# A change to a kernel

A Trainium2 kernel in raw Bass. Each change is traced through the code before it is run; then its result is given, and at the end why.

## The inputs

From the reference program:

~~~python
D_MODEL = 1024
BATCH = 1
SEQ = 256
DEPTH = 2
ATTN_HEADS = 8
ATTN_HEAD_DIM = 64
ATTN_V_DIM = 2 * ATTN_HEAD_DIM
ATTN_WIDTH = ATTN_HEADS * ATTN_V_DIM
Q_BLOCK = 128
NUM_BUCKETS = 32
MAX_DISTANCE = 128
SSM_INNER = 2 * D_MODEL
SSM_HEAD_DIM = 64
SSM_HEADS = SSM_INNER // SSM_HEAD_DIM
SSM_GROUPS = 4
SSM_STATE = 128
SSM_CONV = 5
SSM_CHUNK = 128
SSM_CONV_CH = SSM_INNER + 2 * SSM_GROUPS * SSM_STATE
MOE_GROUPS = 4
MOE_EXPERTS_PER_GROUP = 8
MOE_EXPERTS = MOE_GROUPS * MOE_EXPERTS_PER_GROUP
MOE_TOPK = 2
MOE_FF = 512
MOE_BLOCK = 128
Q_COLS = ATTN_HEADS * 2 * ATTN_HEAD_DIM
K_COLS = ATTN_HEADS * 2 * ATTN_HEAD_DIM
V_COLS = ATTN_WIDTH
Z_COLS = SSM_INNER
XBC_COLS = SSM_CONV_CH
DT_COLS = 2 * SSM_HEADS
GATE_COLS = D_MODEL
SPLITS = list(np.cumsum([Q_COLS, K_COLS, V_COLS, Z_COLS, XBC_COLS, DT_COLS, GATE_COLS]))
IN_COLS = Q_COLS + K_COLS + V_COLS + Z_COLS + XBC_COLS + DT_COLS + 2 * GATE_COLS
RMS_EPS = 1e-6
_drawn_inputs = setup_inputs
def setup_inputs(seed: int = 0) -> dict:
    key = jax.random.key(seed)
    ks = jax.random.split(key, 26)
    f32 = jnp.float32
    L = DEPTH
    def nrm(k, shape, scale):
        return jax.random.normal(k, shape, f32) * scale
    dt0 = jnp.exp(jax.random.uniform(ks[9], (L, 2, SSM_HEADS), f32, math.log(1e-3), math.log(1e-1)))
    return {
        "x": nrm(ks[0], (BATCH, SEQ, D_MODEL), 1.0),
        "norm1_g": 1.0 + nrm(ks[1], (L, D_MODEL), 0.02),
        "w_in": nrm(ks[2], (L, D_MODEL, IN_COLS), D_MODEL ** -0.5),
        "qk_norm_g": 1.0 + nrm(ks[3], (L, 2, ATTN_HEAD_DIM), 0.02),
        "lambda_qk": nrm(ks[4], (L, 4, ATTN_HEAD_DIM), 0.1),
        "attn_head_norm_g": 1.0 + nrm(ks[5], (L, ATTN_V_DIM), 0.02),
        "rel_bias": nrm(ks[6], (NUM_BUCKETS, ATTN_HEADS), 0.5),
        "conv_w": nrm(ks[7], (L, SSM_CONV, SSM_CONV_CH), SSM_CONV ** -0.5),
        "conv_b": nrm(ks[8], (L, SSM_CONV_CH), 0.02),
        "dt_bias": dt0 + jnp.log(-jnp.expm1(-dt0)),
        "a_log": jnp.log(jax.random.uniform(ks[10], (L, 2, SSM_HEADS), f32, 1.0, 16.0)),
        "d_skip": 1.0 + nrm(ks[11], (L, SSM_HEADS), 0.1),
        "ssm_norm_g": 1.0 + nrm(ks[12], (L, SSM_INNER), 0.02),
        "w_attn_out": nrm(ks[13], (L, ATTN_WIDTH, D_MODEL), ATTN_WIDTH ** -0.5),
        "w_ssm_out": nrm(ks[14], (L, SSM_INNER, D_MODEL), SSM_INNER ** -0.5),
        "w_out": nrm(ks[15], (L, D_MODEL, D_MODEL), D_MODEL ** -0.5),
        "norm2_g": 1.0 + nrm(ks[16], (L, D_MODEL), 0.02),
        "w_router_group": nrm(ks[17], (L, D_MODEL, MOE_GROUPS), D_MODEL ** -0.5),
        "b_router_group": nrm(ks[18], (L, MOE_GROUPS), 0.01),
        "w_router_expert": nrm(ks[19], (L, D_MODEL, MOE_EXPERTS), D_MODEL ** -0.5),
        "b_router_expert": nrm(ks[20], (L, MOE_EXPERTS), 0.01),
        "w_exp_gate": nrm(ks[21], (L, MOE_EXPERTS, D_MODEL, MOE_FF), D_MODEL ** -0.5),
        "w_exp_up": nrm(ks[22], (L, MOE_EXPERTS, D_MODEL, MOE_FF), D_MODEL ** -0.5),
        "w_exp_down": nrm(ks[23], (L, MOE_EXPERTS, MOE_FF, D_MODEL), MOE_FF ** -0.5),
    }
def setup_inputs(seed=0):
    import zlib
    import numpy as np
    out = dict(_drawn_inputs(seed))
    spreads = {}
    factors = {'b_router_group': 3.927}
    for name, (base, spread) in spreads.items():
        noise = np.random.default_rng([zlib.crc32(name.encode()), seed]).standard_normal(out[name].shape)
        drawn = base * np.exp(spread * noise) if base else spread * noise
        out[name] = jnp.asarray(drawn.astype(out[name].dtype))
    for name, factor in factors.items():
        out[name] = (out[name] * factor).astype(out[name].dtype)
    return out
~~~

## The kernel

This version passes the check below. Parts that the changes do not touch are left out, as marked.

~~~python
from contextlib import ExitStack
import numpy as np
import concourse.bass as bass
from concourse import mybir
F32 = mybir.dt.float32
F32R = mybir.dt.float32r
BF16 = mybir.dt.bfloat16
I32 = mybir.dt.int32
ALU = mybir.AluOpType
ACT = mybir.ActivationFunctionType
AX = mybir.AxisListType.X
P = 128
D = 1024
DEPTH = 2
TT = 2
KD = D // P
# ... lines 17 to 20 left out
INNER = 2 * D
# ... lines 22 to 40 left out
FB = XB + 6
CHUNKS = 8
HIGHS = 4
# ... lines 44 to 54 left out
REST = (FB + 3) * CHUNKS
# ... lines 56 to 180 left out
class Phase:
    def __init__(self, layer, unit=None, group=None):
        self.layer, self.unit, self.group = layer, unit, group
        self.made = {}
    def plan(self, key):
        return (MIX_PLAN if self.unit is None else UNIT_PLAN)[key]
class Signal:
    def __init__(self, sem, mixer, unit, step=1, credit=0):
        self.sem, self.mixer, self.unit, self.step, self.credit = sem, mixer, unit, step, credit
    def at(self, ph, k):
        v = k * self.step + self.credit
        if ph.unit is not None:
            return self.sem, v + ph.unit * (self.unit * self.step)
        return self.sem, v + ph.layer * (self.mixer * self.step)
    def up(self, ph):
        ph.made[self] = ph.made.get(self, 0) + 1
        return self.sem, self.step
    def made(self, ph):
        return self.at(ph, ph.made[self])
def encoder(nc, x, columns, shared, w_router, w_dt, w_mix, rel_bias, w_exp_gate, w_exp_up, w_exp_down, out):
# ... lines 201 to 204 left out
    with ExitStack() as ctx:
# ... lines 206 to 241 left out
        high = view(slot_at[3] + 2048, HIGHS, COLS, dt=F32R)
        Z = view(slot_at[4], TT, INNER)
# ... lines 244 to 257 left out
        S = view(r_q, TT, PER_GROUP * CAP, dt=F32R)
# ... lines 259 to 276 left out
        junk = view(r_v, 2 * D)
# ... lines 278 to 304 left out
        lamc = sb("lamc", [P, 2, DEPTH])
# ... lines 306 to 309 left out
        vcols = [sb(f"vcol{i}", [P, R1 + R2]) for i in range(DEPTH)]
# ... lines 311 to 318 left out
        small = sb("small", [P, 48])
# ... lines 320 to 345 left out
        def in_layers(name, *how, **more):
            return [sig(f"{name}_{i}", *how, **more) for i in range(DEPTH)]
# ... lines 348 to 364 left out
        sumsq = sig("sumsq", 3 * 2 + 8 + 1 + 2, 0)
        rs_in = sig("rs_in", 8, 0)
# ... lines 367 to 372 left out
        shifted = [once(f"shifted_{i}") for i in range(DEPTH)]
# ... lines 374 to 389 left out
        z_done = sig("z_done", 8, 0)
# ... lines 391 to 414 left out
        def fill(ph, *key):
            bank, n = ph.plan(key)
            sem_ = fills(ph)[bank].up(ph)
            assert ph.made[fills(ph)[bank]] == n, key
# ... lines 419 to 451 left out
        def highs(chunk):
            h = high[:, chunk % HIGHS, :]
            return h.rearrange("p (k c) -> p k c", k=4) if XB <= chunk // CHUNKS < FB else h
        def chunk_free(ph, chunk):
            use = CHUNK_USE[chunk - HIGHS]
# ... lines 457 to 459 left out
        def check_made(ph, signals):
            for name, s in signals.items():
                want = s.mixer if ph.unit is None else s.unit
                assert ph.made.get(s, 0) == want, (name, ph.made.get(s, 0), want)
        block = ctx.enter_context(nc.Block())
        @block.sync
        def _(sp):
# ... lines 467 to 479 left out
                    sp.dma_start(dst, src).then_inc(*small_in.up(ph))
                sp.dma_start(dtw[:, :, :].rearrange("p k c -> p (k c)"), lr(w_dt).rearrange("a p c -> p (a c)")
                             ).then_inc(*dtw_in.up(ph))
            def layer(l, last):
                ph = Phase(l)
                def lr(a):
                    return a[ds(l, 1)]
                blocks = [w_mix[ds(l * BLOCKS + b, 1)].rearrange("a p f -> p (a f)") for b in range(BLOCKS)]
                def load(j, kind, e):
                    n, slot = expert_block(j, kind, e)
                    src = (w_exp_gate, w_exp_up, w_exp_down)[kind][ds(l * EXPERTS + 2 * j + e, 1)]
                    to = (slot4 if kind == 2 else slot8)[slot]
                    sp.dma_start(to.rearrange("p k f -> p (k f)"), src.rearrange("a p f -> p (a f)")
                                 ).then_inc(*loaded[slot].up(ph))
                def load_part(n, part, parts, signal=None):
                    slot, width = ORDER[n % SLOTS], SLOT // parts
                    cols = slice(part * width, (part + 1) * width)
                    src = (w_exp_gate, w_exp_up, w_exp_down)[n % 6 // 2][ds(l * EXPERTS + 2 * (n // 6) + n % 2, 1)]
                    to = (slot4 if n % 6 // 2 == 2 else slot8)[slot]
                    sp.dma_start(to.rearrange("p k f -> p (k f)")[:, cols], src.rearrange("a p f -> p (a f)")[:, cols]
                                 ).then_inc(*(signal or loaded[slot]).up(ph))
                def used(n):
                    j, kind = n // 6, n % 6 // 2
                    return full(ph, *(("g", j), ("u", j), ("y2", j, 1))[kind])
                for i, src in enumerate(blocks):
                    if i < RING:
                        sp.wait_ge(*filled[0 if i else 1].at(ph, 0))
                    else:
                        sp.wait_ge(*full(ph, *BLOCK_USE[i - RING]))
                    sp.dma_start(slot8[i % RING].rearrange("p k c -> p (k c)"), src).then_inc(*loaded[i % RING].up(ph))
                    if l == 0 and i == RING - 1:
                        vectors(0, ph)
                    if i == RING + 1:
                        sp.wait_ge(*filled[4].at(ph, 0))
                        sp.wait_ge(s_skew, 16)
                        sp.dma_start(BT, bass.AP(table_dram.tensor, 0, [[1, P], [WIN, HEADS], [1, 384]])
                                     ).then_inc(*bt_in.up(ph))
                    if i == FB + 7:
                        sp.wait_ge(*full(ph, "mT", XT - 1))
                        load(0, 0, 0)
                    if i == FB + 11:
                        sp.wait_ge(*full(ph, "ws", 1, 1))
                        load(0, 0, 1)
                        load(0, 2, 0)
                sp.wait_ge(*full(ph, "wa", 1, 1))
                load(0, 1, 0)
                sp.wait_ge(*full(ph, "wo", 0, 1))
                load(0, 1, 1)
                sp.wait_ge(*full(ph, "wo", 1, 1))
                load(0, 2, 1)
                load(1, 0, 0)
                load(1, 0, 1)
                sp.wait_ge(*full(ph, "lgT"))
                load(1, 1, 0)
                for part in range(4):
                    sp.wait_ge(*(quarter_used.at(ph, part + 1) if part < 3 else full(ph, "g", 0)))
                    for n in (SLOTS, SLOTS + 1):
                        load_part(n, part, 4)
                for part in range(2):
                    sp.wait_ge(*(full(ph, "u", 0) if part else quarter_used.at(ph, 4)))
                    for n in (SLOTS + 2, SLOTS + 3):
                        load_part(n, part, 2)
                for n in range(SLOTS + 4, 6 * ALL_PAIRS - 4):
                    sp.wait_ge(*used(n - SLOTS))
                    load(n // 6, n % 6 // 2, n % 2)
                    if n == 2 * SLOTS:
                        sp.wait_ge(*flag_ready.at(ph, 1))
                        sp.sem_inc(s_anchor, 1)
                        over = sp.value_load(flag[0:1, 0:1], min_val=0, max_val=1)
                        if not last:
                            channel_vectors(l + 1, Phase(l + 1))
                            vectors(l + 1, Phase(l + 1))
                for kind in (1, 2):
                    first = 6 * (ALL_PAIRS - 1) + 2 * kind
                    for n in (first, first + 1):
                        sp.wait_ge(*used(n - SLOTS))
                    for part in range(QUARTERS):
                        for n in (first, first + 1):
# ... lines 558 to 570 left out
            def up(ph, j, s):
                sp.dma_start(slot8[s].rearrange("p k f -> p (k f)"), w_exp_up[expert(ph, j, s)].rearrange("a p f -> p (a f)")
                             ).then_inc(*over_loaded[ph.layer][s].up(ph))
# ... lines 574 to 590 left out
            for l in range(DEPTH):
                layer(l, l == DEPTH - 1)
            rows = out.rearrange("b (t p) d -> p (b t) d", p=P)
            for t in range(TT):
                for n in range(2):
                    cols = slice(n * COLS, (n + 1) * COLS)
                    sp.wait_ge(*out_of(Phase(DEPTH - 1), "s", ALL_PAIRS - 1, t, n))
# ... lines 598 to 600 left out
        def _(pe):
            for b in range(8):
                pe.sem_inc(filled[b].sem, 1)
                for i in range(DEPTH):
# ... lines 605 to 608 left out
            pe.matmul(PS[0:HEADS, 7, :], rel[:, :], oh.rearrange("p a b -> p (a b)"),
                      start=True, stop=True).then_inc(s_tab, 1)
            def keep_busy(count):
                for _ in range(count):
                    pe.matmul(PS[:, 3, :], identb[:, :], maskb[:, 0:1, :].to_broadcast([P, 4, P]),
                              start=True, stop=True, skip_group_check=True)
            def transpose2(ph, src, key):
                pe.wait_ge(*free(ph, *key))
                for t in range(TT):
                    ins = pe.transpose(bank(ph, *key)[:, t * P:(t + 1) * P], src(t), ident[:, :])
                ins.then_inc(*fill(ph, *key))
            def part_product(ph, keys, chunk, k, last, xh, xl):
                if k == 0:
                    for key in keys:
                        pe.wait_ge(*free(ph, *key))
                pe.wait_ge(*low_ready.at(ph, chunk + 1))
                for t, key in enumerate(keys):
                    ts = slice(t * P, (t + 1) * P)
                    o = bank(ph, *key)
                    pe.matmul(o, xh[:, k, ts], highs(chunk), start=(k == 0), stop=False)
                    pe.matmul(o, xh[:, k, ts], weights(low8, chunk), start=False, stop=False)
                    ins = pe.matmul(o, xl[:, k, ts], highs(chunk), start=False, stop=(k == last))
                    if k == last:
                        ins.then_inc(*fill(ph, *key))
                if k < last:
                    ins.then_inc(*chunk_used.up(ph))
            def product(ph, keys, first, blocks, xh, xl, ahead=None, behind=None):
                last = blocks * CHUNKS - 1
                for k in range(blocks * CHUNKS):
                    if ahead:
                        ahead(k)
                    part_product(ph, keys, first * CHUNKS + k, k, last, xh, xl)
                    if behind:
                        behind(k)
            def layer(l):
                ph = Phase(l)
# ... lines 645 to 650 stand in the diff
                def first_block(k):
                    if k < KD // 2:
                        row_turn(k + KD // 2)
                for k in range(KD // 2):
                    row_turn(k)
                def qk_transpose(b):
                    for t in range(TT):
                        pe.wait_ge(*out_of(ph, "p", b, t))
                        pe.wait_ge(*free(ph, "qkT", b, t))
                        for h in range(4):
                            ins = pe.transpose(bank(ph, "qkT", b, t)[:, h * P:(h + 1) * P],
                                               qkn[:, t, h * P:(h + 1) * P], ident[:, :])
                        ins.then_inc(*fill(ph, "qkT", b, t))
                for b in range(PB):
# ... lines 665 to 671 stand in the diff
                        pe.wait_ge(*free(ph, "dtT"))
                        o = bank(ph, "dtT")[0:2 * SSM_HEADS, 0:TT * P]
                        for k in range(KD):
                            pe.matmul(o, dtwh[:, k, :], hTh[:, k, :], start=(k == 0), stop=False)
# ... lines 676 to 681 stand in the diff
                        for t in range(TT):
                            ins = pe.matmul(PS[:, 4, t * 64:(t + 1) * 64], dts[:, t * P:(t + 1) * P], ident[0:64, 0:64],
                                            start=True, stop=True)
                        ins.then_inc(*fill(ph, "dt"))
                    if b == 5:
                        pe.wait_ge(*a_ready.at(ph, 1))
                        pe.wait_ge(*free(ph, "ac"))
                        for t in range(TT):
                            for d in range(2):
                                pe.matmul(PS[:, 5, t * P + d * 32:t * P + (d + 1) * 32], tri[:, d, :],
                                          av[:, t, d * 32:(d + 1) * 32], start=True, stop=True)
                            ins = pe.matmul(PS[:, 5, t * P + 64:t * P + 128], ones[:, :], av[:, t, :],
                                            start=True, stop=True)
                        ins.then_inc(*fill(ph, "ac"))
                    if b == 7:
                        pe.wait_ge(*parts_ready.at(ph, 1))
                        pe.wait_ge(*free(ph, "cum"))
                        for c in range(TT):
                            for d in range(2):
                                n = (2 * c + d) * P
                                ins = pe.matmul(PS[0:3 * SSM_HEADS, 6, n:n + P],
                                                parts[:, c, d].rearrange("p s h -> p (s h)"), identb[:, :],
                                                start=True, stop=True)
                        ins.then_inc(*fill(ph, "cum"))
                for c in range(CT + 3):
                    if c < CT:
                        pe.wait_ge(*free(ph, "x", c))
                        o = bank(ph, "x", c)[:, 0:TT * P]
                        for half in range(2):
                            chunk = XB * CHUNKS + 2 * c + half
                            pe.wait_ge(*low_ready.at(ph, chunk + 1))
                            wh, wl = highs(chunk), weights(low8, chunk)
                            for i in range(4):
                                k = 4 * half + i
                                pe.matmul(o, wh[:, i, :], hTh[:, k, :], start=(k == 0), stop=False)
# ... lines 717 to 762 left out
                def next_gate(k):
                    part_product(ph, [("ga", 1, t) for t in range(TT)], REST + k, k, CHUNKS - 1, hTh, hTl)
# ... lines 765 to 830 left out
                pe.wait_ge(*z_done.at(ph, UNITS_SCAN))
                def scan_transposes(c):
                    for k in (2 * c, 2 * c + 1):
                        transpose2(ph, lambda t: Z[:, t, k * P:(k + 1) * P], ("mT", k))
# ... lines 835 to 858 left out
                    for t in range(TT):
                        pe.wait_ge(*out_of(ph, "wo", k // 4, t))
                    transpose2(ph, lambda t: X[:, t, k * P:(k + 1) * P], ("h2", k))
                def logits(k):
                    if k == 0:
                        pe.wait_ge(*free(ph, "lgT"))
                    pe.wait_ge(*out_of(ph, "h2", k))
                    return pe.matmul(bank(ph, "lgT")[0:36, 0:TT * P], wr[:, k, :], hT[:, k, :],
                                     start=(k == 0), stop=(k == KD - 1))
                def first_rows(k):
                    if 1 <= k <= 4:
                        row_transposes(k - 1)
                    elif k in (5, 6):
                        for i in (2 * (k - 5), 2 * (k - 5) + 1):
                            logits(i)
                product(ph, both("wo", 1), FB + 12, 1, mgTh, mgTl, behind=first_rows)
                for k in range(KD // 2, KD):
                    row_transposes(k)
                for k in range(KD // 2, KD):
                    ins = logits(k)
                ins.then_inc(*fill(ph, "lgT"))
                pe.wait_ge(*out_of(ph, "lgT"))
                pe.wait_ge(*free(ph, "lg"))
                for t in range(TT):
                    ins = pe.matmul(PS[:, 0, t * 36:(t + 1) * 36], lgs[:, t * P:(t + 1) * P], ident[0:36, 0:36],
                                    start=True, stop=True)
                ins.then_inc(*fill(ph, "lg"))
                keep_busy(20)
                pe.wait_ge(*mask_ready.at(ph, 1))
                pe.wait_ge(*free(ph, "rank"))
                msk = maskh
                pe.matmul(PS[:, 1, 0:32], tris[:, :], msk[:, 0, :], start=True, stop=True)
                pe.matmul(PS[:, 1, 32:64], tris[:, :], msk[:, 1, :], start=True, stop=False)
                pe.matmul(PS[:, 1, 32:64], onesb[:, :], msk[:, 0, :], start=False, stop=True)
                pe.matmul(PS[:, 1, 64:96], onesb[:, :], msk[:, 0, :], start=True, stop=False)
                pe.matmul(PS[:, 1, 64:96], onesb[:, :], msk[:, 1, :], start=False, stop=True
# ... lines 895 to 902 stand in the diff
                    with pe.Fori(1, PASSES) as b:
                        with pe.Fori(0, GROUPS) as g:
                            unit(Phase(l, (b - 1) * GROUPS + g, g))
                    all_passed(pe, over_drained[l], Phase(l, UNITS - 1))
            def scatter(ph, j, t):
                for n in range(2):
                    pe.wait_ge(*out_of(ph, "y2", j, n))
                    pe.wait_ge(*out_of(ph, "G", j))
                    pe.wait_ge(*free(ph, "s", j, t, n))
                    o, pick_t = bank(ph, "s", j, t, n), Gm[:, t * P:(t + 1) * P]
                    pe.matmul(o, pick_t, yeh[:, n, :], start=True, stop=False)
                    pe.matmul(o, pick_t, yel[:, n, :], start=False, stop=True
                              ).then_inc(*fill(ph, "s", j, t, n))
            def first_pass(ph):
                def gather(h, i):
                    key = ("xg", h, i)
                    if i == 0:
                        pe.wait_ge(*S_ready.at(ph, h + 1))
                    pe.wait_ge(*free(ph, *key))
                    for k in (2 * i, 2 * i + 1):
                        for t in range(TT):
                            for part in (XNh, XNl):
                                ins = pe.matmul(bank(ph, *key)[:, (k % 2) * HALF:(k % 2 + 1) * HALF],
                                                part[:, t, k * P:(k + 1) * P], S2[h % 2][:, t, :],
                                                start=(t == 0 and part is XNh), stop=(t == TT - 1 and part is XNl))
                    ins.then_inc(*fill(ph, *key))
                def first_gather(i, t, part):
                    for k in (2 * i, 2 * i + 1):
                        ins = pe.matmul(bank(ph, "xg", 0, i)[:, (k % 2) * HALF:(k % 2 + 1) * HALF],
                                        part[:, t, k * P:(k + 1) * P], S2[0][:, t, :],
                                        start=(part is XNh and t == 0 and k % 2 == 0),
                                        stop=(part is XNl and t == TT - 1), skip_group_check=True)
                    return ins
                pe.wait_ge(*xnh_ready.at(ph, 1))
                pe.wait_ge(*S_ready.at(ph, 1))
# ... lines 938 to 1072 left out
            for l in range(DEPTH):
                layer(l)
        @block.scalar
        def _(act):
            def scaled(ph, dst, key, col):
                act.wait_ge(*full(ph, *key))
                nc.scalar.activation(dst, bank(ph, *key)[:, 0:dst.shape[-1]], ACT.Copy,
                                     scale=vcols[ph.layer][:, col:col + 1]).then_inc(*drain(ph, *key))
            def cast(ph, first, count):
                for chunk in range(first, first + count):
                    b, c = divmod(chunk, CHUNKS)
                    if c == 0:
                        act.wait_ge(*loaded[b % RING].at(ph, b // RING + 1))
                    if chunk >= HIGHS:
                        act.wait_ge(*chunk_free(ph, chunk))
                    nc.scalar.activation(highs(chunk), weights(slot8, chunk), ACT.Copy).then_inc(*high_ready.up(ph))
            def high_of(ph, dst, key, scale=None):
                act.wait_ge(*full(ph, *key))
                nc.scalar.activation(dst, bank(ph, *key)[:, 0:TT * P], ACT.Copy,
                                     **({} if scale is None else {"scale": scale})).then_inc(*tile_high.up(ph))
            def layer(l):
                ph = Phase(l)
                vcol = vcols[l]
                if l == 0:
                    act.wait_ge(s_x, 16)
                for t in range(TT):
                    if l:
                        for n in range(2):
                            act.wait_ge(*out_of(Phase(l - 1), "s", ALL_PAIRS - 1, t, n))
                    nc.scalar.activation(sq[:, t * D:(t + 1) * D], X[:, t, :], ACT.Square,
                                         accum_out=small[:, t:t + 1]).then_inc(*sumsq.up(ph))
                if l == 0:
                    act.wait_ge(s_tab, 1)
                    nc.scalar.activation(rtab.rearrange("p a b -> p (a b)"), PS[0:HEADS, 7, :], ACT.Copy
                                         ).then_inc(s_tabc, 1)
                cast(ph, 0, HIGHS)
# ... lines 1109 to 1114 stand in the diff
                        act.wait_ge(*full(ph, "qkT", b, t))
                        nc.scalar.activation(dst[:, 4 * (b % 2):4 * (b % 2) + 4, t * P:(t + 1) * P],
# ... lines 1117 to 1123 stand in the diff
                    if b == 1:
                        act.wait_ge(*dtw_in.at(ph, 1))
                        nc.scalar.activation(dtwh.rearrange("p k h -> p (k h)"), dtw.rearrange("p k h -> p (k h)"),
                                             ACT.Copy).then_inc(*dtwh_ready.up(ph))
                    if b == 3:
                        act.wait_ge(*full(ph, "dtT"))
                        nc.scalar.activation(dts, bank(ph, "dtT")[0:2 * SSM_HEADS, 0:TT * P], ACT.Copy
                                             ).then_inc(*drain(ph, "dtT"))
                    for t in range(TT):
                        act.wait_ge(*full(ph, "p", b, t))
                        if b < 4:
                            if b:
                                act.wait_ge(*rs_in.at(ph, 1 + b))
                            nc.scalar.activation(sq[:, t * COLS:(t + 1) * COLS], bank(ph, "p", b, t), ACT.Square
                                                 ).then_inc(*sumsq.up(ph))
                        elif b == 4:
                            nc.scalar.activation(V[:, t, 0:COLS], bank(ph, "p", b, t), ACT.Copy
                                                 ).then_inc(*drain(ph, "p", b, t))
                        else:
                            nc.scalar.activation(Z[:, t, (b - 5) * COLS:(b - 4) * COLS], bank(ph, "p", b, t),
                                                 ACT.Silu).then_inc(*drain(ph, "p", b, t))
                        if b < PB - 1 or t == 0:
                            cast(ph, nxt + 2 + t, 1)
                    if b == 4:
                        act.wait_ge(*soft.at(ph, 1))
                        nc.scalar.activation(tmp[2], tmp[1], ACT.Exp, scale=-1.0).then_inc(*softa.up(ph))
                        act.wait_ge(*small_in.at(ph, 2))
                        nc.scalar.activation(bc_al, bc_al, ACT.Exp).then_inc(*softa.up(ph))
                        cast(ph, nxt + 4, 1)
                        act.wait_ge(*soft.at(ph, 2))
                        nc.scalar.activation(tmp[4], tmp[3], ACT.Ln).then_inc(*softa.up(ph))
                        nc.scalar.activation(small[:, 8:10], small[:, 6:8], ACT.Exp).then_inc(*softa.up(ph))
                        cast(ph, nxt + 5, 1)
                        act.wait_ge(*soft.at(ph, 3))
                        nc.scalar.activation(tmp[7], tmp[7], ACT.Ln).then_inc(*softa.up(ph))
                        cast(ph, nxt + 6, 1)
                    elif b < PB - 1:
                        cast(ph, nxt + 4, 3)
                    if 1 <= b <= 4:
                        qk_out(b - 1)
                    if b < PB - 1:
                        cast(ph, nxt + 7, 1)
# ... lines 1166 to 1173 left out
                for c in range(CT + 3):
                    if c + 1 < CT:
                        n = XB * CHUNKS + 2 * (c + 1)
                        cast(ph, n + (c == 0), 2 - (c == 0))
                    elif c == CT - 1:
                        cast(ph, FB * CHUNKS, 2)
                    elif c == CT:
                        cast(ph, FB * CHUNKS + 2, 2)
# ... lines 1182 to 1194 left out
                for i in range(ATT + 2):
                    j, q = i // 2, i % 2
                    c, g = j // SSM_GROUPS, j % SSM_GROUPS
                    if i >= 2:
                        e = i - 2
                        act.wait_ge(*full(ph, "o", e))
                        nc.scalar.activation(YA[:, e % 2, (e // 2) * P:(e // 2 + 1) * P], bank(ph, "o", e)[:, 0:P],
                                             ACT.Copy, scale=small[:, 24 + 2 * (e % 2):25 + 2 * (e % 2)]
# ... lines 1203 to 1213 left out
                                ins = nc.scalar.activation(to[:, ns], PS[:, 4 + d, ns], ACT.Exp,
                                                           bias=ebias[:, c, hc:hc + 1])
                        ins.then_inc(*L_ready.up(ph))
                        if i < TT:
                            act.wait_ge(*full(ph, "cb", i))
                            nc.scalar.activation(cbt[:, i * SSM_GROUPS:(i + 1) * SSM_GROUPS, :].rearrange("p g l -> p (g l)"),
                                                 bank(ph, "cb", i), ACT.Copy).then_inc(*drain(ph, "cb", i))
                    if 0 <= i - 1 < ATT:
                        e = i - 1
                        act.wait_ge(*full(ph, "aT", e))
                        if e >= 2:
                            act.wait_ge(*full(ph, "o", e - 2))
                        nc.scalar.activation(atT[:, e % 2, :], bank(ph, "aT", e)[:, 0:TT * P], ACT.Copy
                                             ).then_inc(*drain(ph, "aT", e))
                    if i < ATT:
                        act.wait_ge(*nmx_ready.at(ph, i + 1))
                        for m in range(2):
                            ins = nc.scalar.activation(lg[:, i % 2, m, :], lg[:, i % 2, m, :], ACT.Exp,
                                                       bias=small[:, 16 + 2 * (i % 2) + m:17 + 2 * (i % 2) + m],
                                                       accum_out=small[:, 20 + 2 * (i % 2) + m:21 + 2 * (i % 2) + m])
                        ins.then_inc(*p_ready.up(ph))
                    for name, b, k in (() if i else tuple(feed(-1))) + tuple(feed(i)):
                        cast(ph, b * CHUNKS + k + HIGHS, 1)
                        if k == CHUNKS - 1:
                            for t in range(TT):
                                dst = {"v1": V[:, t, COLS:], "ga": sga[0][:, t, :], "gm": sgm[0][:, t, :]}[name]
                                act.wait_ge(*full(ph, name, 0, t))
                                nc.scalar.activation(dst, bank(ph, name, 0, t), ACT.Copy
                                                     ).then_inc(*drain(ph, name, 0, t))
                    if i < ATT and q == 0:
                        act.wait_ge(*full(ph, "st", j))
                        if j:
                            act.wait_ge(*full(ph, "off", j - 1))
                        nc.scalar.activation(stb[:, :], bank(ph, "st", j), ACT.Copy).then_inc(*drain(ph, "st", j))
                cast(ph, REST + 4, 2)
# ... lines 1249 to 1263 stand in the diff
                        nc.scalar.activation(to[:, t, :], bank(ph, name, 1, t), ACT.Sigmoid
                                             ).then_inc(*drain(ph, name, 1, t))
                sigmoid("ga", sga[1])
                for c in range(CHUNKS):
                    cast(ph, REST + 12 + c, 1)
                    for k in (2 * c, 2 * c + 1):
                        high_of(ph, ymTh[:, k, :], ("mT", k), vcol[:, GS + k:GS + k + 1])
                sigmoid("gm", sgm[1])
                for name, to in (("ga", sga[0]), ("gm", sgm[0])):
# ... lines 1273 to 1279 stand in the diff
                cast(ph, REST + 44, 22)
                for k in range(KD // 2):
                    high_of(ph, mgTh[:, k, :], ("gT", k))
                cast(ph, REST + 66, 6)
                for k in range(KD // 2, KD):
                    high_of(ph, mgTh[:, k, :], ("gT", k))
                cast(ph, REST + 72, 8)
                for n in range(2):
                    for t in range(TT):
                        act.wait_ge(*out_of(ph, "wo", n, t))
                        nc.scalar.activation(sq[:, (2 * n + t) * COLS:(2 * n + t + 1) * COLS],
                                             X[:, t, n * COLS:(n + 1) * COLS], ACT.Square,
                                             accum_out=small[:, 2 * n + t:2 * n + t + 1]).then_inc(*sumsq.up(ph))
                    for k in ((4, 6, 7) if n else (0, 2)):
                        scaled(ph, hT[:, k, :], ("h2", k), G2 + k)
                act.wait_ge(*full(ph, "lgT"))
                nc.scalar.activation(lgs, bank(ph, "lgT")[0:36, 0:TT * P], ACT.Copy).then_inc(*drain(ph, "lgT"))
                act.wait_ge(*r_ready.at(ph, 1))
                act.wait_ge(*sumsq.made(ph))
                for t in range(TT):
                    ins = nc.scalar.activation(XNh[:, t, :], X[:, t, :], ACT.Copy, scale=st[:, 64 + t:65 + t])
                ins.then_inc(*xnh_ready.up(ph))
                def gathered_out(h, i):
                    act.wait_ge(*full(ph, "xg", h, i))
                    for k in (2 * i, 2 * i + 1):
                        ins = nc.scalar.activation(xgT2[h % 2][:, k, :],
                                                   bank(ph, "xg", h, i)[:, (k % 2) * HALF:(k % 2 + 1) * HALF],
                                                   ACT.Copy, scale=vcol[:, G2 + k:G2 + k + 1])
                    ins.then_inc(*drain(ph, "xg", h, i))
                for i in (0, 2):
                    gathered_out(0, i)
                act.wait_ge(*soft.at(ph, 4))
                nc.scalar.activation(rs4[:, 1], rs4[:, 0], ACT.Exp).then_inc(*rexp.up(ph))
                act.wait_ge(*soft.at(ph, 5))
                nc.scalar.activation(r1[:, 5, :], r1[:, 4, :], ACT.Exp).then_inc(*rexp.up(ph))
                check_made(ph, {"high_ready": high_ready, "tile_high": tile_high, "sumsq": sumsq, "u_ready": u_ready,
# ... lines 1316 to 1365 left out
            for l in range(DEPTH):
                layer(l)
        @block.vector
        def _(dve):
            v = nc.vector
            for b in range(8):
                dve.sem_inc(drained[b].sem, 1)
                for i in range(DEPTH):
# ... lines 1374 to 1376 left out
            for i in range(DEPTH):
                v.memset(lamc[:, 0, i:i + 1], lam_init(i)).then_inc(s_const, 1)
                v.memset(lamc[:, 1, i:i + 1], 1.0 - lam_init(i)).then_inc(s_const, 1)
            dve.wait_ge(s_const, 2 * DEPTH)
            dve.wait_ge(s_pool, POOL_CONSTS)
            def head_scales(ph):
                def link(ins):
                    ins.then_inc(*lam_step.up(ph))
                    dve.wait_ge(*lam_step.made(ph))
                dve.wait_ge(*small_in.at(ph, 2))
                link(v.tensor_tensor(small[:, 12:13], vcols[ph.layer][:, GHN:GHN + 1],
                                     lamc[:, 1, ds(ph.layer, 1)], ALU.mult))
                for i in range(2):
                    link(v.tensor_tensor(bc_lq[:, 2 * i, :], bc_lq[:, 2 * i, :], bc_lq[:, 2 * i + 1, :], ALU.mult))
                    link(v.tensor_reduce(small[:, 6 + i:7 + i], bc_lq[:, 2 * i, :], AX, ALU.add))
                check_made(ph, {"lam": lam_step})
            def layer(l):
                ph = Phase(l)
                def link(ins):
                    ins.then_inc(*dve_step.up(ph))
                    dve.wait_ge(*dve_step.made(ph))
                def rsqrt(n, count, width, done=None):
                    var, half, y, a, r = (st[:, o:o + n] for o in (0, 16, 32, 48, 64))
                    v.tensor_scalar(var, var, 1.0 / width, EPS, ALU.mult, ALU.add).then_inc(*rs_in.up(ph))
                    dve.wait_ge(*rs_in.made(ph))
                    link(v.tensor_scalar(half.bitcast(I32), var.bitcast(I32), 1, None, ALU.logical_shift_right))
                    link(v.tensor_scalar(y.bitcast(I32), half.bitcast(I32), -1.0, 1597463007.0, ALU.mult, ALU.add))
                    for step in range(3):
# ... lines 1405 to 1408 left out
                        if step == 2 and done:
                            ins.then_inc(*done.up(ph))
                            dve.wait_ge(*done.made(ph))
# ... lines 1412 to 1424 left out
                def norm_rows(count, sums, done):
                    dve.wait_ge(*sumsq.at(ph, sums))
                    link(v.tensor_copy(st[:, 0:TT], small[:, 0:TT]))
# ... lines 1428 to 1437 left out
                for b in range(4):
                    for t in range(TT):
                        dve.wait_ge(*sumsq.at(ph, 2 + 2 * b + t + 1))
# ... lines 1441 to 1463 left out
                dve.wait_ge(*soft.made(ph))
# ... lines 1465 to 1478 left out
                link(v.tensor_tensor(small[:, 10:11], small[:, 9:10], small[:, 8:9], ALU.subtract))
                link(v.tensor_tensor(small[:, 10:11], small[:, 10:11], lamc[:, 0, ds(l, 1)], ALU.subtract))
# ... lines 1481 to 1488 left out
                def in_parts(to, ready):
# ... lines 1490 to 1494 left out
                    dve.wait_ge(*ready.made(ph))
# ... lines 1496 to 1517 left out
                for i in range(ATT + 2):
                    j, q = i // 2, i % 2
                    c, g = j // SSM_GROUPS, j % SSM_GROUPS
                    if 0 <= i - 1 < ATT:
                        e = i - 1
                        rr = small[:, 24 + 2 * (e % 2):26 + 2 * (e % 2)]
# ... lines 1524 to 1526 left out
                        link(v.reciprocal(rr, small[:, 20 + 2 * (e % 2):22 + 2 * (e % 2)]))
                        rho = small[:, 28 + e % 2:29 + e % 2]
                        link(v.scalar_tensor_tensor(out=rho, in0=rr[:, 1:2], scalar=small[:, 10:11],
                                                    in1=small[:, 20 + 2 * (e % 2):21 + 2 * (e % 2)],
# ... lines 1531 to 1536 left out
                    if i < ATT:
# ... lines 1538 to 1546 left out
                        v.tensor_reduce(small[:, 16 + 2 * (i % 2):18 + 2 * (i % 2)], lg[:, i % 2], AX, ALU.max,
# ... lines 1548 to 1554 left out
                    if i < ATT:
# ... lines 1556 to 1558 left out
                        if q:
                            d = 1 - c
                            dve.wait_ge(*full(ph, "off", j))
                            if j >= 2:
                                dve.wait_ge(*z_done.at(ph, j - 1))
# ... lines 1564 to 1576 left out
                dve.wait_ge(*sumsq.at(ph, 11))
                link(v.tensor_reduce(st[:, 0:16], junk.rearrange("p (h d) -> p h d", d=P), AX, ALU.add))
# ... lines 1579 to 1586 left out
                dve.wait_ge(*sumsq.at(ph, 13))
                link(v.tensor_copy(st[:, 0:TT], small[:, 0:TT]))
# ... lines 1589 to 1600 left out
                for h in range(HEADS):
                    low_of(yaTh[:, h, :], yaTl[:, h, :], ("yT", h), KD + XT + h + 1, small[:, 12:13])
# ... lines 1603 to 1623 left out
                dve.wait_ge(*sumsq.at(ph, 17))
                link(v.tensor_tensor(st[:, 0:TT], small[:, 0:TT], small[:, TT:2 * TT], ALU.add))
# ... lines 1626 to 1703 left out
                for j in range(ALL_PAIRS):
# ... lines 1705 to 1717 left out
                    if j == ALL_PAIRS // 2 and l + 1 < DEPTH:
                        head_scales(Phase(l + 1))
                add(ph, ALL_PAIRS - 1)
                check_made(ph, {"dve_step": dve_step, "rs_in": rs_in, "xn_ready": xn_ready, "soft": soft,
# ... lines 1722 to 1755 left out
            def unit(ph):
# ... lines 1757 to 1765 left out
                dve.wait_ge(*over_step[ph.layer].made(ph))
                dve.wait_ge(*over_S[ph.layer].made(ph))
# ... lines 1768 to 1785 left out
            for l in range(DEPTH):
                layer(l)
        @block.gpsimd
        def _(pool):
            g_ = nc.gpsimd
            made = [0]
            def const(ins):
                made[0] += 1
                ins.then_inc(s_pconst, 1)
                pool.wait_ge(s_pconst, made[0])
# ... lines 1796 to 1824 left out
            def layer(l):
# ... lines 1826 to 1836 left out
                low(2 * CHUNKS, FB * CHUNKS + HIGHS)
# ... lines 1838 to 1850 left out
                def finish(j):
                    c, g = j // SSM_GROUPS, j % SSM_GROUPS
                    z_ = Z[:, c, g * COLS:(g + 1) * COLS]
                    pool.wait_ge(*out_of(ph, "y", j))
                    g_.tensor_tensor(z_, z_, ybuf[:, j % 2, :], ALU.mult).then_inc(*z_done.up(ph))
                def fed(i):
                    for _, b, k in (() if i else tuple(feed(-1))) + tuple(feed(i)):
                        low(b * CHUNKS + k + HIGHS, b * CHUNKS + k + HIGHS + 1)
# ... lines 1859 to 1882 left out
                low(REST + HIGHS, BLOCKS * CHUNKS)
                check_made(ph, {"low_ready": low_ready, "xd": xd_ready, "xD": xD_ready, "yo": yo_ready, "z": z_done})
            for l in range(DEPTH):
# ... lines 1886 to 1892 left out
def laid_out(inputs):
    a = {name: np.asarray(v) for name, v in inputs.items()}
    def by_partition(w):
        return w.reshape(DEPTH, -1, P).transpose(0, 2, 1)
# ... lines 1897 to 1900 left out
    a["shared"] = np.concatenate([a[n].reshape(DEPTH, -1) for n in ("dt_bias", "a_log", "d_skip", "b_router_group",
                                                                    "b_router_expert", "lambda_qk")], axis=1)
    def rows_by_partition(w):
        return w.reshape(DEPTH, KD, P, -1).transpose(0, 2, 1, 3).reshape(DEPTH, P, -1)
# ... lines 1905 to 1911 left out
    a["w_mix"] = np.concatenate(parts, axis=1).reshape(DEPTH * BLOCKS, P, SLOT)
    for name in ("w_exp_gate", "w_exp_up", "w_exp_down"):
        w = a[name]
        w = w.reshape(DEPTH * EXPERTS, w.shape[2] // P, P, w.shape[3]).transpose(0, 2, 1, 3)
        a[name] = w.reshape(DEPTH * EXPERTS, P, SLOT)
# ... lines 1917 to 1935 left out
~~~

## The check

Each version is built for the chip and then run in the instruction-level simulator with its race detector on. The run must end, and the outputs must be finite and agree with the reference within bounds. A version can fail by a data race, a semaphore race, a deadlock, NaN or inf, wrong values, a read of memory that it has not written, or a refusal by the build. The simulator fills memory that was never written with NaN and refuses most reads of bytes that still belong to an earlier tile.

## Change 1, to the kernel above

~~~diff
--- before.py
+++ after.py
@@ -645,6 +645,8 @@
                 if l == 0:
                     keep_busy(24)
                     pe.wait_ge(s_tabc, 1)
+                else:
+                    keep_busy(9)
                 pe.wait_ge(*xn_ready.at(ph, 2))
                 def row_turn(k):
                     transpose2(ph, lambda t: XN[:, t, k * P:(k + 1) * P], ("hT", k))
@@ -665,7 +667,7 @@
                     product(ph, [("p", b, t) for t in range(TT)], b, 1, hTh, hTl,
                             ahead=None if b else lambda k: pe.wait_ge(*out_of(ph, "hT", k)),
                             behind=None if b else first_block)
-                    if 1 <= b <= 4:
+                    if 1 <= b <= 4 and b != 2:
                         qk_transpose(b - 1)
                     if b == 2:
                         pe.wait_ge(*dtwl_ready.at(ph, 1))
@@ -676,6 +678,7 @@
                             pe.matmul(o, dtwh[:, k, :], hTl[:, k, :], start=False, stop=False)
                             ins = pe.matmul(o, dtwl[:, k, :], hTh[:, k, :], start=False, stop=(k == KD - 1))
                         ins.then_inc(*fill(ph, "dtT"))
+                        qk_transpose(1)
                     if b == 3:
                         pe.wait_ge(*out_of(ph, "dtT"))
                         pe.wait_ge(*free(ph, "dt"))
@@ -895,8 +898,6 @@
                           ).then_inc(*fill(ph, "rank"))
                 keep_busy(5)
                 over = first_pass(ph)
-                if l + 1 < DEPTH:
-                    keep_busy(26)
                 check_made(ph, {f"filled{b}": filled[b] for b in range(8)} | {"chunk_used": chunk_used})
                 with pe.If(over > 0):
                     all_passed(pe, drained, ph)
@@ -1109,6 +1110,8 @@
                 act.wait_ge(*columns_in.at(ph, 1))
                 for k in range(KD):
                     high_of(ph, hTh[:, k, :], ("hT", k), vcol[:, G1 + k:G1 + k + 1])
+                    if k >= KD // 2:
+                        cast(ph, HIGHS + k - KD // 2, 1)
                 def qk_out(b):
                     dst = qT if b < 2 else kT
                     for t in range(TT):
@@ -1117,7 +1120,6 @@
                                              bank(ph, "qkT", b, t).rearrange("p (h t) -> p h t", h=4), ACT.Copy,
                                              scale=vcol[:, GQ + b // 2:GQ + b // 2 + 1]
                                              ).then_inc(*drain(ph, "qkT", b, t))
-                cast(ph, HIGHS, HIGHS)
                 for b in range(PB):
                     nxt = (b + 1) * CHUNKS
                     cast(ph, nxt, 2)
@@ -1249,15 +1251,7 @@
                 act.wait_ge(*out_of(ph, "o", ATT - 1))
                 act.wait_ge(*out_of(ph, "o", ATT - 2))
                 nc.scalar.activation(junk, YA.rearrange("p t d -> p (t d)"), ACT.Square).then_inc(*sumsq.up(ph))
-                cast(ph, REST + 6, 2)
-                act.wait_ge(*rs_in.at(ph, 6))
-                act.wait_ge(*z_done.at(ph, 8))
-                for t in range(TT):
-                    if t:
-                        act.wait_ge(*sumsq.made(ph))
-                    nc.scalar.activation(junk, Z[:, t, :], ACT.Square, accum_out=small[:, t:t + 1]
-                                         ).then_inc(*sumsq.up(ph))
-                cast(ph, REST + 8, 4)
+                cast(ph, REST + 6, 6)
                 def sigmoid(name, to):
                     for t in range(TT):
                         act.wait_ge(*full(ph, name, 1, t))
@@ -1273,7 +1267,15 @@
                     act.wait_ge(*out_of(ph, name, 0, 1))
                     both = to.rearrange("p t c -> p (t c)")
                     nc.scalar.activation(both, both, ACT.Sigmoid).then_inc(*gate_ready.up(ph))
-                cast(ph, REST + 20, 16)
+                act.wait_ge(*rs_in.at(ph, 6))
+                act.wait_ge(*z_done.at(ph, 8))
+                for t in range(TT):
+                    cast(ph, REST + 20 + 3 * t, 3)
+                    if t:
+                        act.wait_ge(*sumsq.made(ph))
+                    nc.scalar.activation(junk, Z[:, t, :], ACT.Square, accum_out=small[:, t:t + 1]
+                                         ).then_inc(*sumsq.up(ph))
+                cast(ph, REST + 26, 10)
                 for h in range(HEADS):
                     cast(ph, REST + 36 + h, 1)
                     high_of(ph, yaTh[:, h, :], ("yT", h), small[:, 12:13])
~~~

### Trace

1. The diff, in order.
   - PE, start of `layer(1)`: `keep_busy(9)` added, which writes PSUM bank 3.
   - PE, b == 2: `qk_transpose(1)` moves behind the "dtT" products.
   - PE: `keep_busy(26)` after `first_pass` removed.
   - ACT: casts of chunks 4 to 7 move into the hT loop, one after each of k = 4..7. The later `cast(ph, HIGHS, HIGHS)` goes.
   - ACT: the two Z squares (into `junk`, sums into `small[:, 0:2]`), with the waits on `rs_in` 6 and `z_done` 8, move from before the mT loop to after the gate sigmoids. Casts REST+6..11 become one call, and REST+20..35 are split 3, 3, 10.

2. The `keep_busy` pair. Both forms write bank 3 from `identb` and `maskb` with no wait and no increment. The old 26 were issued behind `first_pass(ph)`, and the new 9 are issued behind the same point plus the overflow branch. Does a drain of bank 3 now overlap? The new place has no fewer PE waits before it than the old one had, because only `pe.If` stands between. On the overflow path `all_passed` comes first. `start=True` matmuls leave nothing accumulated that a later group could pick up, since that group's own first matmul starts afresh. Nothing new here.

3. Casts of chunks 4 to 7. Can ACT block PE? PE runs `row_turn` 0..3, then product chunk 0, then `behind(0)`, which is `row_turn(4)`.
   - ACT k = 4: `high_of` waits full ("hT", 4), issued after chunk 0's last matmul. `cast(4)` then waits for chunk 0's use, which is already met.
   - k = 5: full ("hT", 5) comes after chunk 1, and cast 5 needs chunk 1.
   - k = 7: full ("hT", 7) comes after chunk 3, and cast 7 needs chunk 3.
   PE chunk 4 needs high and low of chunk 4 and out_of ("hT", 4), and ACT produced both highs by then. Chunk order stays 0..3, 4..7, 8, so the counts in `high_ready` keep their meaning. This closes on `if k < KD // 2: row_turn(k + KD // 2)`.

4. `qk_transpose(1)` after dtT. PE at b = 2 now does "dtT", then qkT (1, 0) and (1, 1). ACT takes `qk_out(1)` at the end of its b = 2 and "dtT" at its b = 3. Does dtT need anything from ACT behind `qk_out(1)`? `dtwh` is cast at ACT b = 1, and `dtwl_ready` is made elsewhere from it, so there is no cycle through ACT. `fill` asserts the per-bank number from MIX_PLAN. If dtT and qkT of block 1 shared a bank, that assert would trip. The plan lines are left out, so this stays unproven.

5. Sums and counts of the moved squares. `sumsq` per layer: 2 + 8 + 1 = 11, then Z gives 12 and 13, then four more give 17. The order of increments on ACT is unchanged, and DVE still waits 11, 13 and 17. `small[:, 0:2]` is next written in the wo loop behind `out_of(ph, "wo", n, t)`. `junk` is rewritten at t = 0 behind `rs_in` 6, which follows DVE's reduce of `junk`, and t = 1 waits on `sumsq.made`. These close.

6. Does DVE hold up mT? ACT now completes `high_of` for mT 0..15 before sumsq 12 and 13. DVE stands at `dve.wait_ge(*sumsq.at(ph, 13))` somewhere around its mT lows. Casts REST+20..22 need chunks REST+16..18 used by the ws product, which needs the mT lows. If the mT lows stand after that wait, the machine stops. They lie either in lines 1579 to 1586 or in 1589 to 1600, both left out. A possible deadlock, undecided by the printed lines.

7. Who else touches Z? `Z = view(slot_at[4], TT, INNER)` is 2 × 2048 fp32 = 16384 bytes per partition, placed at weight slot 4. Expert blocks are DMAed to slots by `sp.dma_start(to.rearrange(...), src...)` in `load`. The first one:
   `if i == FB + 7: sp.wait_ge(*full(ph, "mT", XT - 1)); load(0, 0, 0)`.
   "mT" is the transpose of Z: `transpose2(ph, lambda t: Z[:, t, k * P:(k + 1) * P], ("mT", k))`. Full of mT 15 is PE's last read of Z, and the memory whose release that wait most likely expresses is Z. The lines of ORDER are left out, but the later expert loads wait for ws, wa and wo, so the mT wait likely fits slot 4.

8. Was the old ACT read of Z covered by that wait? Old order on ACT: square Z t = 0, square t = 1, then `high_of` of mT 0, 1 and so on. PE fills mT 15 behind `free(ph, *key)`. With 16 mT keys over at most 8 banks, that needs an earlier mT tile to be drained. The low of that tile uses the high half, which `high_of` makes (`tile_high`), and that stands behind both squares in ACT's in-order queue. `z_done` 8 also stood before. So full ("mT", 15) implied that the squares were under way or done, with the drains behind them.

9. New order on ACT: mT 14 and 15 highs at c = 7, `sigmoid("gm")`, two gate sigmoids, cast REST+20..22, square t = 0, cast REST+23..25, square t = 1. Cast REST+20 waits for chunk REST+16, the first ws chunk. REST+23 waits for REST+19, and REST+25 for REST+21. So Z is read only when ws is already running, well after full ("mT", 15).

10. Does SP have another wait that comes after the squares? At i = FB + 7 it also passed `full(ph, *BLOCK_USE[i - RING])`. `high` begins at slot_at[3] + 2048, inside slot 3, so the ring can hold at most slots 0..2. With RING = 3 that is block FB + 4, the last gate block, chunks REST+8..15. That needs ACT's cast of REST+15, made at c = 3 of the mT loop, ahead of both squares. A smaller ring would give FB + 5, chunks REST+16..23. Cast REST+23 does follow square t = 0. In neither case does SP wait on `sumsq` before `load(0, 0, 0)`.

11. Does ACT wait for SP instead? Its only `loaded` waits are for mixer blocks. So the DMA's 16 KiB write over slot 4 and ACT's reads `Z[:, 0, :]` and `Z[:, 1, :]` have no edge either way. The Trainium skill's page on DMA gives the completion semaphore as the ordering an author has, and its SBUF page has DMA and engine ports separate, so no hardware stall orders them. The overlap is real: the transfer starts at about mT 15, while ACT still has sigmoids, casts and two 2048-element squares ahead.

12. Weighing. Steps 2, 3 and 5 close. Step 4 (a build assert) and step 6 (a deadlock) depend on lines left out. Steps 7 to 11 show that the moved read of Z lost the mT bank chain that ordered it before the first expert load. With the race detector on, the forecast is a data race between `load(0, 0, 0)` and the Z squares. Deadlock at sumsq 13 is the next likeliest.

Verdict before the run: it fails with a data race (chance of passing: 12 in 100).

### Result

The version failed with a data race.

~~~text
RaceCondition: Single-core race (core 0)
READ(view25_73) without proper synchronization with prior op WRITE(view6_54) that updates loaded4 to 16, but this READ only waited on loaded4 >= 0. The prior op is SDMA packets on HWDGE queue of SP (qSPDynamicHW) engines 0,1,2,3,4,5,6,7,8,9,10,11,12,13,14,15 (#31 on engine 0).
Prior Instruction I-185 :  SP DMACopy wait:S[filled7]>=14 out=[dt.float32@view6_54_set:[[4096, 128], [1, 4096]]] in=[dt.float32@in_w_exp_gate_dram_set:[[4096, 128], [1, 4096]]] queue=qSPDynamicHW mode=Copy oob_is_err=True cce_op=AluOpType.bypass single_packet=False ant_dge_precooked=True  update:S[loaded4]+=16
Current Instruction I-15194 : ACT Activation out=[dt.float32@view65_113_set:[[2048, 128], [1, 2048]], dt.float32@small_set:[[48, 128], [1, 1]]] in=[dt.float32@view25_73_set:[[4096, 128], [1, 2048]], 0, 1, 0] func=ActivationFunctionType.Square  update:S[sumsq]++1
~~~

## Trying a fix

Steps 7 to 11 found this. I-185, SP's `load(0, 0, 0)`, waits only for filled7 >= 14, which is likely "mT" 15, and writes slot 4. I-15194 is a moved Z square. SP needs `sumsq` 13 before that load; the squares can stay where the change put them.

~~~diff
--- before.py
+++ after.py
@@ -517,4 +517,5 @@
                     if i == FB + 7:
                         sp.wait_ge(*full(ph, "mT", XT - 1))
+                        sp.wait_ge(*sumsq.at(ph, 13))
                         load(0, 0, 0)
                     if i == FB + 11:
~~~

Both Z squares now complete before slot 4 is overwritten. The wait adds no increment. Before the second square ACT casts up to REST+25, in block FB+6, which SP has already issued, so no cycle runs through SP. ACT passed sixteen mT highs, so DVE's mT lows were not all behind `sumsq` 13. Remaining risks are left-out uses of the `junk` region and a yT dependency of the first ws chunks on DVE. A pass is more likely. Chance of passing: 77 in 100.

The patched version passed the check.

The run confirms that waiting for `sumsq` 13 before `load(0, 0, 0)` removes the race and brings no deadlock; the patched version was not run on a chip. The patch cures the fault and keeps the moved squares. It gives up the overlap of that load with the squares. The forecast's doubts about `junk` and yT rested on left-out lines; neither stopped the run.

## Why change 1 failed

Deciding rule: a buffer may be reloaded only after every engine's last read of it is ordered before the DMA. The check enforces it, and the Trainium skill's DMA page makes the issuing engine's wait the means. Before the change both squares stood ahead of every mT `high_of`, so the last mT fill likely followed them through bank reuse. A chip could be harmed: weights may replace Z before it is squared and spoil the norm sums.

The trace in hindsight. The forecast was right. Steps 7 to 11 decided it: slot 4, the mT wait, the moved squares and the missing edge to SP. Step 8 rests on the left-out mix plan and drain lines, and step 10's ring size is inferred from the `high` view. Step 7 inferred the load's slot from the printed waits, since the lines of ORDER are left out, and `loaded4` confirms it. Step 4's doubt about the `fill` assert is settled, since the kernel built. Step 6's deadlock doubt is settled by the patched version, which passes with the same ACT order and even makes SP wait for `sumsq` 13. No second fault was established.

To carry over. When a read is moved later on an engine's queue, find the DMA that next overwrites the buffer and check that its wait still implies that read is complete, rather than only another engine's read of the same bytes.
